# A change to a kernel

A Trainium2 kernel in Tile for eight cores. Each change is traced through the code before it is run; then its result is given, and at the end why.

## The inputs

From the reference program:

~~~python
D_MODEL = 1024
BATCH = 1
SEQ = 256
DEPTH = 2
CHUNK = 64
MIX_WIDTH = D_MODEL
N_MIXERS = 4
GROUP_WIDTH = MIX_WIDTH // N_MIXERS
POOL_WINDOWS = (2, 4, 8, 16)
POOL_GROUP = GROUP_WIDTH // len(POOL_WINDOWS)
SGU_HEADS = 4
SGU_BLOCK = 128
SGU_HEAD_DIM = GROUP_WIDTH // SGU_HEADS
LRU_BLOCKS = 4
LRU_BLOCK_DIM = GROUP_WIDTH // LRU_BLOCKS
CONV_WIDTH = 4
LRU_C = 8.0
HGRN_HEADS = 4
HGRN_HEAD_DIM = GROUP_WIDTH // HGRN_HEADS
N_IN_SLICES = 9
IN_WIDTH = N_IN_SLICES * GROUP_WIDTH
D_FF = 7 * D_MODEL // 2
N_EXPERTS = 8
TOP_K = 2
N_DENSE = (DEPTH + 1) // 2
N_MOE = DEPTH // 2
EPS = 1e-6
MIN_FORGET = 1e-30
kernel_name = 'hybrid_stream_block'
~~~

## The kernel

This version passes the check below. Parts that the changes do not touch are left out, as marked.

~~~python
import numpy as np
import ml_dtypes
import concourse.bass as bass
import concourse.tile as tile
from concourse import mybir
from concourse.dve_ops import TENSOR_MUL_SAT
BF = mybir.dt.bfloat16
F32 = mybir.dt.float32
AF = mybir.ActivationFunctionType
OP = mybir.AluOpType
G8 = [list(range(8))]
H4 = ("core_a", "core_b")
A8 = ("core_a", "core_b", "hbm")
EPS = 1e-6
def input_shard_spec():
    return {
        "w_mod": (None, None, A8),
        "b_mod": (None, A8),
        "w_out": (None, None, A8),
        "pool_w": (None, H4, None, None),
        "pool_scale": (None, H4),
        "sgu_ws": (None, H4, None, None),
# ... lines 23 to 38 left out
def _tables():
    bf = ml_dtypes.bfloat16
    ident = np.eye(128, dtype=np.float32)
# ... lines 42 to 52 left out
    for L in (1, 2, 4, 8):
        lv.append((s // (2 * L) == t // (2 * L)) & (s % (2 * L) < L) & (t % (2 * L) >= L))
    for i, m in enumerate(lv):
        m6[:, i, :] = np.tile(m.astype(np.float32), (4, 1))
# ... lines 57 to 59 left out
    t = np.arange(128)[None, :]
    qm = np.zeros((128, 4, 32), np.float32)
    for p in range(128):
        qm[p, p // 32, :] = 1.0
    tri = (s <= t).astype(np.float32)
    blk = (s // 64 == t // 64).astype(np.float32) / 256.0
    sel = np.zeros((128, 128), np.float32)
    sel[np.arange(128), np.arange(128)] = 1.0
    dup = np.concatenate([np.eye(64), np.eye(64)], 1)
    dup = np.concatenate([dup, dup], 0)
    iot = np.tile(np.arange(1, 257, dtype=np.float32)[None, :], (128, 1))
    consts = np.concatenate(
        [ident, m6.reshape(128, -1), qm.reshape(128, -1), tri, blk, dup, iot], axis=1
    )
    return consts.astype(bf), pool.astype(bf)
def kernel(tc, ins, outs):
    nc = tc.nc
    V, S, PE, GP, SP = nc.vector, nc.scalar, nc.tensor, nc.gpsimd, nc.sync
    ET = mybir.EngineType
# ... lines 79 to 82 left out
    NB = 14
    I32 = mybir.dt.int32
    with tc.sbuf_pool(name="cst", bufs=1) as cst, tc.sbuf_pool(name="wk", bufs=1) as wk, \
            tc.sbuf_pool(name="wt", bufs=1) as wp, tc.psum_pool(name="ps", bufs=8) as pp, \
            tc.manual_schedule(engines={ET.Activation, ET.PE, ET.DVE, ET.Pool}):
        def ps():
            return pp.tile([128, 512], F32, name="ps", tag="ps")
        def psb():
            return pp.tile([128, 1024], BF, name="psb", tag="ps")
        def t_(name, shape, dt=F32, pool=wk, **kw):
            return pool.tile(shape, dt, name=name, tag=kw.pop("tag", name), **kw)
        def c_(name, shape, dt=BF):
            return cst.tile(shape, dt, name=name, tag=name)
        gate = [None]
        def ld(out_, in_):
            d = SP.dma_start(out=out_, in_=in_)
            if gate[0] is not None:
                tc.add_manual_dep(d.ins, gate[0].ins.name,
                                  mybir.DependencyInfo(mybir.DependencyClass.Sync, mybir.DependencyReason.DATA),
                                  reason="pace the weight loads")
            return d
        def wtile(name, shape):
            return wp.tile(shape, BF, name=name, tag="mw", bufs=NB)
        def load_mod(l):
            v = ins["w_mod"][l].rearrange("(k p) n -> p k n", p=128)
            w = [wtile(f"wm{l}{q}", [128, 8, 384]) for q in range(2)]
            for q in range(2):
                ld(w[q][:], v[:, :, q * 384:(q + 1) * 384])
            return w
        S.preload_act_table_set("exp_and_others")
        xt = t_("xt", [128, 2, 1024], BF, tag="yg")
        SP.dma_start(out=xt[:], in_=ins["x"][0].rearrange("(b p) d -> p b d", p=128))
        c8 = c_("c8", [8, 128])
        GP.dma_start(out=c8[:], in_=ins["c"][0].rearrange("(k p) -> k p", p=128))
        con = c_("con", [128, cnp.shape[1]])
        S.dma_start(out=con[:, 0:128], in_=ctab[:, 0:128])
        vrow, prow = c_("vrow", [52, 128]), c_("prow", [34, 128])
        GP.memset(prow[:], 0.0)
        S.dma_start(out=vrow[0:12, :], in_=ins["b_mod"][:, :].rearrange("l (m p) -> (l m) p", p=128))
        S.dma_start(out=vrow[12:28, :], in_=ins["norm_mix"][:, :].rearrange("l (k p) -> (l k) p", p=128))
        S.dma_start(out=vrow[28:44, :], in_=ins["norm_ffn"][:, :].rearrange("l (k p) -> (l k) p", p=128))
        S.dma_start(out=vrow[44:52, :], in_=ins["norm_final"][:].rearrange("(k p) -> k p", p=128))
        wm0 = load_mod(0)
        for m, nme in enumerate(("pool_out_norm", "sgu_out_norm", "lru_out_norm", "hgrn_out_norm")):
            SP.dma_start(out=prow[(m // 2) * 8:(m // 2) * 8 + 8, (m % 2) * 64:(m % 2) * 64 + 64], in_=ins[nme][:, :].rearrange("l (h q) -> (l h) q", q=64))
        SP.dma_start(out=prow[16:24, 0:64], in_=ins["conv_w"][:, :, :].rearrange("l k c -> (l k) c"))
        SP.dma_start(out=prow[26:28, 0:64], in_=ins["lru_ba"][:, :])
        SP.dma_start(out=prow[26:28, 64:128], in_=ins["lru_bx"][:, :])
        SP.dma_start(out=prow[28:30, 0:64], in_=ins["lru_lambda"][:, :])
        SP.dma_start(out=prow[30:32, 0:64], in_=ins["pool_scale"][:, :])
        for hf in range(2):
            SP.dma_start(out=prow[24:26, hf * 64:hf * 64 + 64], in_=ins["conv_b"][:, :])
            SP.dma_start(out=prow[32:34, hf * 64:hf * 64 + 64], in_=ins["hgrn_gamma"][:, :])
        o = 0
        views = []
        for n in (128, 160, 128, 128, 128, 128, 256):
            views.append(con[:, o:o + n])
            o += n
        ident, m5, qm, tri, blk, dup, iot = views
        m5 = m5.rearrange("p (l t) -> p l t", l=5)
        qm = qm.rearrange("p (q t) -> p q t", q=4)
        sp_pid = SP.partition_id()
        sp_h = SP.snap(sp_pid // 2)
        v_pid = V.partition_id()
        v_h = V.snap(v_pid // 2)
        v_j = V.snap(v_pid % 2)
        FS = (5, 6, 3, 8, 4, 1)
        def load_wf(l, wf=None, parts=range(6)):
            wf = wf or wtile(f"wf{l}", [128, 8, 384])
            v = ins["w_in"][l].rearrange("(k p) n -> p k n", p=128)
            for i in parts:
                ld(wf[:, :, i * 64:(i + 1) * 64], v[:, :, bass.ds(FS[i] * 256 + sp_h * 64, 64)])
            return wf
        def load_wtk(l):
            wtk = wtile(f"wtk{l}", [128, 8, 384])
            v = ins["w_in"][l].rearrange("(k p) n -> p k n", p=128)
            ld(wtk[:, :, 0:256], v[:, :, 512:768])
            ld(wtk[:, :, 256:320], v[:, :, bass.ds(sp_h * 64, 64)])
            ld(wtk[:, :, 320:384], v[:, :, bass.ds(7 * 256 + sp_h * 64, 64)])
            return wtk
        def load_wout(l):
            w = t_("wo", [128, 8, 128], BF)
            v = ins["w_out"][l].rearrange("(m h q) n -> m q h n", m=4, q=64)
            for m in range(4):
                ld(w[(m % 2) * 64:(m % 2) * 64 + 64, m // 2::2, :], v[m])
            return w
        wf0 = load_wf(0, None, range(0, 3))
        wtk0 = wtile("wtk0", [128, 8, 384])
        win = [(wf0, wtk0), None]
        def small(eng, tl, src):
            eng.dma_start(out=tl, in_=src)
        wax, ws = c_("wax", [64, 2, 128]), c_("ws", [128, 2, 128])
        small(GP, wax[:, :, 0:64], ins["lru_wa"][:, 0].rearrange("l i j -> i l j"))
        small(GP, wax[:, :, 64:128], ins["lru_wx"][:, 0].rearrange("l i j -> i l j"))
        small(GP, ws[:], ins["sgu_ws"][:, 0].rearrange("l t s -> t l s"))
        pw, sgb = c_("pw", [64, 2, 64]), c_("sgb", [1, 2, 128])
        gain, pm = c_("gain", [128, 2, 8]), c_("pm", [128, 2, 256])
        rw, rb = c_("rw", [128, 8, 8]), c_("rb", [1, 8])
        wo = [None, None]
        def later_loads():
            v = ins["w_in"][0].rearrange("(k p) n -> p k n", p=128)
            load_wf(0, wf0, range(3, 6))
            ld(con[:, 128:], ctab[:, 128:])
            ld(wtk0[:, :, 0:256], v[:, :, 512:768])
            ld(wtk0[:, :, 256:320], v[:, :, bass.ds(sp_h * 64, 64)])
            ld(wtk0[:, :, 320:384], v[:, :, bass.ds(7 * 256 + sp_h * 64, 64)])
            ld(pm[:], ptab[bass.ds(sp_h, 1)].rearrange("o p b t -> p (o b) t"))
            ld(pw[:], ins["pool_w"][:, 0].rearrange("l i j -> i l j"))
            ld(sgb[:], ins["sgu_b"][:, 0:1].rearrange("l o t -> o l t"))
        ones, ones64, RS1, xpad = c_("ones", [128, 128]), c_("ones64", [128, 64]), c_("RS1", [128, 256]), c_("xpad", [64, 259])
        zt = c_("zt", [128, 128])
        V.memset(ones[:], 1.0)
        V.memset(ones64[:], 1.0 / 64)
        V.memset(RS1[64:128, :], 1.0)
        V.memset(xpad[:, 0:3], 0.0)
        V.memset(zt[:], 0.0)
        wz = c_("wz", [128, 512])
        V.memset(wz[:], 0.0)
        one32 = c_("one32", [1, 128], F32)
        V.memset(one32[:], 1.0)
        id32 = c_("id32", [128, 128], F32)
        V.tensor_copy(id32[:], ident)
        PM = {}
        for L in (1, 2, 4, 8, 16, 32, 64):
            PM[L] = c_(f"PM{L}", [128, 2, 128], F32)
            GP.memset(PM[L][:], 1.0)
        def warm(n):
            p_ = ps()
            for _ in range(n):
                PE.matmul(p_[:], wz[:, 0:128], wz[:], start=True, stop=True)
        def rsq(dst, src, tmp):
            S.activation(tmp, src, AF.Ln, bias=EPS)
            S.activation(dst, tmp, AF.Exp, scale=-0.5)
        def sil2(dst, th, x):
            V.scalar_tensor_tensor(dst, th, 1.0, x, OP.add, OP.mult)
        xall = t_("xall", [128, 8, 130])
        xall = xall[:].bitcast(BF)
        for q in range(2):
            p_ = psb()
            for kk in range(4):
                for b in range(2):
                    k = q * 4 + kk
                    PE.transpose(p_[:, kk * 256 + b * 128: kk * 256 + (b + 1) * 128], xt[:, b, k * 128:(k + 1) * 128], ident)
            V.tensor_copy(xall[:, q * 4:(q + 1) * 4, 0:256], p_[:].rearrange("p (k t) -> p k t", k=4))
        ssx = c_("ssx", [128, 2], F32)
        for b in range(2):
            junk = wk.tile([128, 1024], BF, name="junk", tag="sq")
            S.activation(junk[:], xt[:, b, :], AF.Square, accum_out=ssx[:, b:b + 1])
        cps = psb()
        PE.transpose(cps[:, 0:8], c8[:], ident[0:8, 0:8])
        cth = c_("cth", [128, 8], F32)
        S.activation(cth[:], cps[:, 0:8], AF.Tanh, scale=0.5)
        cact = c_("cact", [128, 8])
        sil2(cact[:], cth[:], cps[:, 0:8])
        S.preload_act_table_set("natural_log_exp_and_others")
        def collective(dst, src, **kw):
            with tc.collective(replica_groups=G8, shared_outs=[dst], sems=1) as cc:
                (r,) = cc.sems
                n = cc.remote_dma_broadcast_einops(dst, src, remote_sem=r, **kw)
                cc.wait_inc(r, n, acquire=[dst])
        def reduce_own(part, tag, meanwhile=None):
            got = t_("got" + tag, [128, 8, 256], BF, tag=tag)
            collective(got[:], part[:], rearrange="R p S t -> S p R t")
            if meanwhile is not None:
                meanwhile()
            p_ = ps()
            for r in range(8):
                PE.matmul(p_[:, 0:256], ident, got[:, r, :], start=(r == 0), stop=(r == 7))
            return p_
        mo_gate = []
        def do_mod(l, w):
            mp = ps()
            for m in range(6):
                for k in range(8):
                    PE.matmul(mp[:, m:m + 1], w[m // 3][:, k, (m % 3) * 128:(m % 3) * 128 + 128], cact[:, k:k + 1], start=(k == 0), stop=(k == 7))
            mo = c_(f"mo{l}", [128, 6], F32)
            mg = V.scalar_tensor_tensor(mo[:], mp[:, 0:6], 0.5, bmod[:, l, :], OP.mult, OP.add)
            mc = c_(f"mc{l}", [128, 8, 6], F32)
            mo_gate.append(mg)
            collective(mc[:], mo[:], repeat="R p m -> S p R m")
            return mc
        def mod_cols(l, mc):
            mcf = mc[:].rearrange("p r m -> p (r m)")
            gc = c_(f"gc{l}", [128, 2, 8], F32)
            V.scalar_tensor_tensor(gc[:, 0, :], mcf[:, 8:16], 1.0, nmix[:, l, :], OP.add, OP.mult)
            shb = c_(f"shb{l}", [128, 2, 8])
            V.tensor_copy(shb[:, 0, :], mcf[:, 0:8])
            i_ = V.tensor_copy(shb[:, 1, :], mcf[:, 24:32])
            V.scalar_tensor_tensor(gc[:, 1, :], mcf[:, 32:40], 1.0, nffn[:, l, :], OP.add, OP.mult)
            go = c_(f"go{l}", [128, 2], F32)
            V.tensor_copy(go[:, 0:1], mcf[:, bass.ds(v_pid + 16, 1)])
            V.tensor_copy(go[:, 1:2], mcf[:, bass.ds(v_pid + 40, 1)])
            return mcf, gc, shb, go, i_
        xown = c_("xown", [128, 256], F32)
        V.tensor_copy(xown[:], xall[:, bass.ds(v_pid, 1), 0:256].rearrange("p o t -> p (o t)"))
        wsT = c_("wsT", [128, 2, 128])
        cdg = c_("cdg", [64, 2, 4, 128])
        vcf, pcf, baxh = c_("vcf", [128, 52], F32), c_("pcf", [128, 34], F32), c_("baxh", [128, 2], F32)
        bmod = vcf[:, 0:12].rearrange("p (l m) -> p l m", l=2)
        nmix = vcf[:, 12:28].rearrange("p (l k) -> p l k", l=2)
        nffn = vcf[:, 28:44].rearrange("p (l k) -> p l k", l=2)
        nfin = vcf[:, 44:52]
        cvwf = pcf[0:64, 16:24].rearrange("p (l k) -> p l k", l=2)
        cvbf, lam, pscf, gam = pcf[:, 24:26], pcf[0:64, 28:30], pcf[0:64, 30:32], pcf[:, 32:34]
        lamf, la, c2, c16 = (c_(n, [64, 2], F32) for n in ("lamf", "la", "c2", "c16"))
        lbt, hc = c_("lbt", [128, 1], F32), c_("hc", [128, 4], F32)
        def derive_params():
            p_ = psb()
            PE.transpose(p_[:, 0:34], prow[:], ident[0:34, 0:34])
            V.tensor_copy(pcf[:], p_[:, 0:34])
            V.tensor_copy(gain[:].rearrange("p l (h a) -> p a l h", a=2), p_[:, 0:16].rearrange("p (a l h) -> p a l h", a=2, l=2))
            V.tensor_scalar(baxh[:], pcf[:, 26:28], 0.5, None, OP.mult)
        def derive_taps(l):
            for k in range(4):
                GP.tensor_scalar(cdg[:, l, k, :], dup[0:64, :], cvwf[:, l, k:k + 1], None, OP.mult)
        def derive_ws():
            for l in range(2):
                p_ = psb()
                PE.transpose(p_[:, 0:128], ws[:, l, :], ident)
                V.tensor_mul(wsT[:, l, :], p_[:, 0:128], tri)
        def derive_tanh():
            V.tensor_sub(lbt[:], gam[:, 1:2], gam[:, 0:1])
            S.activation(lbt[:], lbt[:], AF.Tanh, scale=0.5)
            V.tensor_scalar(hc[:, 0:1], lbt[:], -0.25, 0.25, OP.mult, OP.add)
            V.tensor_scalar(hc[:, 1:2], lbt[:], 0.25, 0.75, OP.mult, OP.add)
            V.tensor_scalar(hc[:, 2:3], lbt[:], 0.125, -0.125, OP.mult, OP.add)
            V.tensor_scalar(hc[:, 3:4], lbt[:], -0.125, 0.125, OP.mult, OP.add)
        def derive_log():
            V.scalar_tensor_tensor(la[:], lam, -1.0, lam, OP.mult, OP.min)
            S.activation(la[:], la[:], AF.Exp)
            S.activation(la[:], la[:], AF.Ln, bias=1.0)
            V.tensor_scalar(lamf[:], lam, 0.0, None, OP.min)
            V.tensor_sub(c2[:], lamf[:], la[:])
            V.tensor_scalar(c2[:], c2[:], 4.0, None, OP.mult)
            V.tensor_scalar(c16[:], c2[:], 2.0, None, OP.mult)
        def norm(ss):
            ln = wk.tile([128, 2], F32, name="nln", tag="nln", bufs=2)
            rs = wk.tile([128, 2], F32, name="nrs", tag="nrs", bufs=2)
            si = wk.tile([128, 2], BF, name="nsi", tag="nsi", bufs=2)
            S.activation(ln[:], ss, AF.Ln, scale=1.0 / 1024, bias=EPS)
            S.activation(rs[:], ln[:], AF.Exp, scale=-0.5)
            S.activation(si[:], ln[:], AF.Exp, scale=0.5)
            return rs, si
        def token_ss(xa):
            ss = wk.tile([128, 2], F32, name="nss", tag="nss", bufs=2)
            i_ = V.tensor_reduce(ss[:], xa[:, :, 256:260].bitcast(F32).rearrange("p r b -> p b r"), mybir.AxisListType.X, OP.add)
            return ss[:]
        def split_r(rs):
            rh = wk.tile([128, 2, 2], BF, name="nrh", tag="nrh", bufs=2)
            V.tensor_copy(rh[:, 0, :], rs[:])
            V.tensor_sub(rh[:, 1, :], rs[:], rh[:, 0, :])
            return rh
        def spread_r(rh):
            p_ = ps()
            for b in range(2):
                for i in range(2):
                    PE.matmul(p_[:, b * 128:(b + 1) * 128], rh[:, i, b:b + 1].to_broadcast([128, 128]), ident, start=(i == 0), stop=(i == 1))
            R_ = t_("R_", [128, 256])
            V.tensor_copy(R_[:], p_[:, 0:256])
            return R_
        def spread_s(si):
            p_ = ps()
            for b in range(2):
                PE.matmul(p_[0:1, b * 128:(b + 1) * 128], si[:, b:b + 1], ident, start=True, stop=True)
            srow = t_("srow", [1, 256], BF)
            S.copy(srow[:], p_[0:1, 0:256])
            return srow
        p_ = psb()
        PE.transpose(p_[:, 0:52], vrow[:], ident[0:52, 0:52])
        V.tensor_copy(vcf[:], p_[:, 0:52])
        mod = [None, None]
        mc0 = do_mod(0, wm0)
        gate[0] = mo_gate[0]
        later_loads()
        rs0, _si = norm(ssx[:])
        R0 = spread_r(split_r(rs0))
        R0b = t_("R0b", [128, 256], BF)
        S.copy(R0b[:], R0[:])
        xr0 = t_("xr0", [128, 8, 256], BF, tag="ys")
        for k in range(8):
            V.tensor_mul(xr0[:, k, :], xall[:, k, 0:256], R0b[:])
        derive_params()
        warm(10)
        derive_log()
        derive_taps(0)
        mod[0] = mod_cols(0, mc0)
        def gained(xa, g):
            xg = t_("xg", [128, 8, 256], BF)
            for k in range(8):
                V.tensor_scalar(xg[:, k, :], xa[:, k, 0:256], g[:, k:k + 1], None, OP.mult)
            return xg
        def bias_rows(sh, ws_):
            rows = []
            for i, w in enumerate(ws_):
                n = w.shape[2]
                p_ = ps()
                for k in range(8):
                    PE.matmul(p_[0:1, 0:n], sh[:, k:k + 1], w[:, k, :], start=(k == 0), stop=(k == 7))
                r_ = wk.tile([1, n], BF, name="brow", tag=f"brow{i}", bufs=1)
                S.copy(r_[:], p_[0:1, 0:n])
                rows.append(r_)
            return rows
        def share(psrc, g, at_x=None):
            xs_ = t_("xs", [128, 130])
            xs = xs_[:].bitcast(BF)
            V.scalar_tensor_tensor(xs[:, 0:256], psrc, g, xown[:], OP.mult, OP.add)
            sqx = t_("sqx", [128, 256], BF)
            V.tensor_mul(sqx[:], xs[:, 0:256], xs[:, 0:256])
            p_ = ps()
            for b in range(2):
                PE.matmul(p_[:, b:b + 1], sqx[:, b * 128:(b + 1) * 128], ones[:, 0:1], start=True, stop=True)
            gate[0] = V.tensor_copy(xs[:, 256:260].bitcast(F32), p_[:, 0:2])
            xa = t_("xall", [128, 8, 130])
            collective(xa[:], xs_[:], repeat="R p t -> S p R t")
            xa = xa[:].bitcast(BF)
            V.scalar_tensor_tensor(xown[:], psrc, g, xown[:], OP.mult, OP.add)
            if at_x is not None:
                at_x()
            warm(8)
            return xa
        moe = []
        def load_moe(cnt_):
            for _ in range(cnt_):
                i = len(moe)
                if i < 14:
                    w = wtile(f"mw{i}", [128, 2, 8, 256])
                    e, q = i // 7, i % 7
                    for n, nme in enumerate(("moe_w1", "moe_w3")):
                        ld(w[:, n], ins[nme][0, e].rearrange("(k p) n -> p k n", p=128)[:, :, q * 256:(q + 1) * 256])
                else:
                    w = wtile(f"mw{i}", [128, 14, 256])
                    q, e = (i - 14) // 2, (i - 14) % 2
# ... lines 415 to 417 left out
        def mixers(l, xa, ss, at_y=None, at_x=None, fill=lambda: None, filled=None):
            wf, wtk = win[l]
            mcf, gc, shb, go, _ = mod[l]
            if l == 0:
                xg = t_("xg", [128, 8, 256], BF)
                for k in range(8):
                    V.tensor_scalar(xg[:, k, :], xr0[:, k, :], gc[:, 0, k:k + 1], mcf[:, k:k + 1], OP.mult, OP.add)
            else:
                rs, si = norm(ss)
                xg = t_("xg", [128, 8, 256], BF)
                rh = None
                for k in range(8):
                    if k == 4:
                        rh = split_r(rs)
                    V.tensor_scalar(xg[:, k, :], xa[:, k, 0:256], gc[:, 0, k:k + 1], None, OP.mult)
            def feat(c0):
                p_ = ps()
                for k in range(8):
                    PE.matmul(p_[:, 0:256], wf[:, k, c0:c0 + 128], xg[:, k, :], start=(k == 0), stop=(l == 0 and k == 7))
                return p_
            def feat_bias(p_, c0):
                if l:
                    PE.matmul(p_[:, 0:256], brow[0][0:1, c0:c0 + 128], srow[0:1, :], start=False, stop=True)
            def toks(p_, b, ks):
                for k in ks:
                    PE.matmul(p_[:, 0:384], xg[:, k, b * 128:(b + 1) * 128], wtk[:, k, :], start=(k == 0), stop=(l == 0 and k == 7))
                if l and ks[-1] == 7:
                    PE.matmul(p_[:, 0:384], srow[0:1, b * 128:(b + 1) * 128], brow[1][0:1, :], start=False, stop=True)
            psC = feat(0)
            if l:
                srow = spread_s(si)
                R = spread_r(rh)
# ... lines 450 to 463 left out
            else:
                for w in (1, 0):
                    for b in range(2):
                        S.activation(thH[b * 64:b * 64 + 64, w, :], psC[w * 64:w * 64 + 64, b * 128:(b + 1) * 128], AF.Tanh, scale=0.5)
                V.tensor_copy(xpad[:, 3:259], psB[0:64, 0:256])
                for b in range(2):
                    sil2(Qr[b * 64:b * 64 + 64, :], thH[b * 64:b * 64 + 64, 0, :], psC[0:64, b * 128:(b + 1) * 128])
            Fp = t_("Fp", [128, 256])
            if l == 0:
                V.tensor_scalar(Fp[:, 0:128], thH[:, 1, :], 0.5, 0.5, OP.mult, OP.add)
            else:
                V.tensor_scalar(Fp[:, 0:128], thH[:, 1, :], hc[:, 0:1], hc[:, 1:2], OP.mult, OP.add)
            V.tensor_scalar(Fp[:, 0:128], Fp[:, 0:128], 1e-30, None, OP.max)
            P = {1: Fp[:, 0:128]}
            off, L = 128, 1
            def pm_fill(L):
                n = 64 // L
                pv = P[L].rearrange("p (n s) -> p n s", s=2)
                kv = PM[L][:, 0, :].rearrange("p (n s l) -> p n s l", s=2, l=L)
                qv = PM[L][:, 1, :].rearrange("p (n s l) -> p n s l", s=2, l=L)
                GP.tensor_copy(kv[:, :, 0, :], pv[:, :, 1:2].to_broadcast([128, n, L]))
                GP.tensor_copy(qv[:, :, 1, :], pv[:, :, 0:1].to_broadcast([128, n, L]))
            pm_fill(1)
            KQ = wk.tile([128, 2, 128], F32, name="KQ", tag="KQ", bufs=5)
            between = [lambda: V.tensor_mul(KQ[:, 1, :], Qr[:], P[1]),
                       lambda: V.tensor_scalar(KQ[:, 0, :], P[1], -0.5, 0.5, OP.mult, OP.add)]
            while L < 64:
                n = 64 // L
# ... lines 492 to 499 left out
            wos = t_("wos", [128, 8, 128], BF)
            GP.tensor_mul(wos[:], wo[l][:], gain[:, l, :].unsqueeze(2).to_broadcast([128, 8, 128]))
            if l:
                vg = t_("vg", [128, 256])
                V.tensor_mul(vg[64:128, :], psB[64:128, 0:256], R[64:128, :])
            psA = feat(256)
            feat_bias(psA, 256)
            psT = [ps(), ps()]
            toks(psT[0], 0, range(0, 2))
            psX = ps()
            for k in range(4):
                PE.matmul(psX[:, 0:256], cdg[:, l, k, :], xpad[:, k:k + 256], start=(k == 0), stop=(k == 3))
            toks(psT[0], 0, range(2, 8))
            xc2 = t_("xc2", [128, 256])
            xcb = t_("xcb", [64, 256], BF)
            S.activation(xcb[:], psX[0:64, 0:256], AF.Identity, bias=cvbf[0:64, l:l + 1])
            S.activation(xc2[64:128, :], psX[64:128, 0:256], AF.Identity, bias=cvbf[64:128, l:l + 1])
            thg = t_("thg", [128, 256])
            S.activation(thg[64:128, :], vg[64:128, :] if l else psB[64:128, 0:256], AF.Tanh, scale=0.5)
            psG = ps()
            PE.matmul(psG[:, 0:256], wax[:, l, :], xcb[:], start=True, stop=True)
            thG = t_("thG", [128, 256])
            S.activation(thG[:], psG[:, 0:256], AF.Tanh, scale=0.5, bias=baxh[:, l:l + 1])
            aa = t_("aa", [64, 256])
            S.activation(aa[:], thG[0:64, :], AF.Exp, scale=c2[:, l:l + 1], bias=c2[:, l:l + 1])
            st = t_("st", [64, 256])
            S.activation(st[:], thG[0:64, :], AF.Exp, scale=c16[:, l:l + 1], bias=c16[:, l:l + 1])
            S.preload_act_table_set("gelu_apprx_tanh_and_others")
            psS = [ps(), ps()]
            def diag(idx, Kt, Qt):
                for b in range(2):
                    for qd in range(4):
                        c0 = qd * 32
                        PE.matmul(psS[b][c0:c0 + 32, idx * 32:idx * 32 + 32], Kt[b * 64:b * 64 + 64, c0:c0 + 32],
                                  Qt[b * 64:b * 64 + 64, c0:c0 + 32], start=True, stop=True)
            def off_blocks(L, KQ):
                for b in range(2):
                    for c0 in range(0, 128, 2 * L):
                        PE.matmul(psS[b][c0:c0 + L, 256 + c0 + L:256 + c0 + 2 * L], KQ[b * 64:b * 64 + 64, 0, c0:c0 + L],
                                  KQ[b * 64:b * 64 + 64, 1, c0 + L:c0 + 2 * L], start=True, stop=True)
            def up(L):
                nk = wk.tile([128, 2, 128], F32, name="KQ", tag="KQ", bufs=5)
                V.tensor_mul(nk[:], KQ[:], PM[L][:])
                return nk
            for b in range(2):
                PE.matmul(psS[b][:, 256:384], zt[b * 64:b * 64 + 64, :], zt[b * 64:b * 64 + 64, :], start=True, stop=True)
            diag(0, KQ[:, 0, :], Qr)
            diag(1, KQ[:, 0, :], KQ[:, 1, :])
            KQ = up(1)
            toks(psT[1], 1, range(0, 3))
            diag(2, KQ[:, 0, :], KQ[:, 1, :])
            KQ = up(2)
            toks(psT[1], 1, range(3, 6))
            uu = t_("uu", [128, 256])
            if l:
# ... lines 555 to 557 left out
            tok = t_("tok", [128, 2, 128], BF)
            S.activation(vf[:, 0, :], psT[0][:, 0:256], AF.Gelu_apprx_tanh, scale=rs[:, 0:1] if l else 1.0)
            S.activation(tok[:, 0, :], psT[0][:, 256:384], AF.Copy, scale=rs[:, 0:1] if l else 1.0)
            S.activation(uu[:], vA[:] if l else psA[:, 0:256], AF.Gelu_apprx_tanh)
            diag(3, KQ[:, 0, :], KQ[:, 1, :])
            KQ = up(4)
            toks(psT[1], 1, range(6, 8))
            S.activation(vf[:, 1, :], psT[1][:, 0:256], AF.Gelu_apprx_tanh, scale=rs[:, 1:2] if l else 1.0)
            S.activation(tok[:, 1, :], psT[1][:, 256:384], AF.Copy, scale=rs[:, 1:2] if l else 1.0)
            diag(4, KQ[:, 0, :], KQ[:, 1, :])
            KQ = up(8)
            off_blocks(16, KQ)
            KQ = up(16)
            off_blocks(32, KQ)
            KQ = up(32)
            off_blocks(64, KQ)
            Sf = t_("Sf", [128, 2, 128], BF)
            for b in range(2):
                S.copy(Sf[:, b, :], psS[b][:, 256:384])
            S.preload_act_table_set("natural_log_exp_and_others")
            gx = t_("gx", [64, 256])
            sil2(gx[:], thG[64:128, :], xc2[64:128, :])
            sm = t_("sm", [128, 2, 5, 32])
            for b in range(2):
                V.tensor_mul(sm[:, b], psS[b][:, 0:160].rearrange("p (l t) -> p l t", l=5), m5)
            Kx, Qx = t_("Kx", [64, 128]), t_("Qx", [64, 128])
            V.tensor_mul(Qx[:], KQ[64:128, 1, :], PM[64][64:128, 1, :])
            V.tensor_mul(Kx[:], KQ[0:64, 0, :], PM[64][0:64, 0, :])
            for _ in range(3):
                fill()
            ps3 = ps()
            PE.matmul(ps3[:, 0:128], Kx[:], Qx[:], start=True, stop=True)
            sr = t_("sr", [128, 2, 32])
            V.tensor_reduce(sr[:], sm[:].rearrange("p b l t -> p b t l"), mybir.AxisListType.X, OP.add)
            Sd = t_("Sd", [128, 2, 4, 32], BF)
            V.tensor_mul(Sd[:], qm.unsqueeze(1).to_broadcast([128, 2, 4, 32]), sr[:].unsqueeze(2).to_broadcast([128, 2, 4, 32]))
            s3 = t_("s3", [128, 128], BF)
            V.tensor_copy(s3[:], ps3[:, 0:128])
            V.tensor_scalar(st[:], st[:], 1.0, 1.0, OP.min, OP.subtract)
            psD = ps()
            for b in range(2):
                PE.matmul(psD[0:64, 0:256], tok[:, b, 0:64], pm[:, b, :], start=(b == 0), stop=(b == 1))
            psO = ps()
            for b in range(2):
                oo = psO[64:128, b * 128:(b + 1) * 128]
                vt = tok[:, b, 64:128]
                PE.matmul(oo, vt, Sd[:, b].rearrange("p q t -> p (q t)"), start=True, stop=False)
                PE.matmul(oo, vt, Sf[:, b, :], start=False, stop=(b == 0))
                if b == 1:
                    PE.matmul(oo, tok[:, 0, 64:128], s3[:], start=False, stop=True)
            mv = t_("mv", [128, 2, 2])
            for b in range(2):
                bs = wk.tile([128, 6], F32, name="bs", tag="bs", bufs=2)
                V.bn_stats(bs[:], vf[:, b, :])
                V.bn_aggr(mv[:, b, :], bs[:])
            dT = t_("dT", [64, 256], BF)
            V.tensor_copy(dT[:], psD[0:64, 0:256])
            sqo = t_("sqo", [128, 256], BF)
            S.activation(sqo[64:128, :], psO[64:128, 0:256], AF.Square)
            S.activation(st[:], st[:], AF.Ln, scale=-0.25, bias=1e-37)
            S.activation(st[:], st[:], AF.Exp, scale=0.5)
            rsq(mv[:, :, 1], mv[:, :, 1], mv[:, :, 1])
            psN = ps()
            PE.matmul(psN[64:128, 0:256], ones64[64:128, :], sqo[64:128, :], start=True, stop=True)
            rso = t_("rso", [128, 256])
            rsq(rso[64:128, :], psN[64:128, 0:256], rso[64:128, :])
            psP = ps()
            PE.matmul(psP[0:64, 0:256], pw[:, l, :], dT[:], start=True, stop=True)
            y2 = t_("y2", [128, 2, 256], BF)
            S.activation(y2[0:64, 0, :], psP[0:64, 0:256], AF.Copy, scale=pscf[:, l:l + 1])
            og = t_("og", [128, 256])
            sil2(og[64:128, :], thg[64:128, :], vg[64:128, :] if l else psB[64:128, 0:256])
            V.scalar_tensor_tensor(og[64:128, :], psO[64:128, 0:256], 0.5, og[64:128, :], OP.mult, OP.mult)
            if l == 0:
                derive_ws()
            V.tensor_mul(gx[:], gx[:], st[:])
            hh = t_("hh", [64, 256])
            V.tensor_tensor_scan(hh[:], aa[:], gx[:], 0.0, OP.mult, OP.add)
            GP.tensor_mul(y2[0:64, 1, :], uu[0:64, :], hh[:])
            for _ in range(3):
                fill()
            vn = t_("vn", [128, 2, 64], BF)
            psZ = ps()
            for b in range(2):
                V.tensor_scalar(vn[:, b, :], vf[:, b, bass.ds(v_h * 64, 64)], mv[:, b, 0:1], mv[:, b, 1:2], OP.subtract, OP.mult)
                zz = psZ[64:128, b * 128:(b + 1) * 128]
                PE.matmul(zz, ones[0:1, 0:64], sgb[:, l, :], start=True, stop=False)
                PE.matmul(zz, vn[:, b, :], wsT[:, l, :], start=False, stop=True)
            V.tensor_mul(y2[64:128, 1, :], og[64:128, :], rso[64:128, :])
            V.tensor_mul(y2[64:128, 0, :], uu[64:128, :], psZ[64:128, 0:256])
            ysd = t_("ysd", [128, 256], BF)
            gate[0] = V.tensor_copy(ysd[:], y2[:, bass.ds(v_j, 1), :].rearrange("p o t -> p (o t)"))
            if l == 0:
                ld(f2[:], ins["ffn_w2"][0].rearrange("(f p) n -> p f n", p=112))
                load_moe(1)
            else:
                load_moe(2)
            yg = t_("yg", [128, 8, 256], BF)
            collective(yg[:], ysd[:], repeat="R p t -> S p R t")
            if filled is not None:
                filled()
            if l == 0:
                derive_taps(1)
            after = at_y() if at_y is not None else None
            warm(6 if l == 0 else 9)
            sq = t_("sq", [128, 8, 256], BF)
            V.tensor_mul(sq[:, 0:8:2, :], yg[:, 0:8:2, :], yg[:, 0:8:2, :])
            S.activation(sq[0:64, 1:8:2, :], yg[0:64, 1:8:2, :], AF.Square)
            if after is not None:
                after()
            RS0 = t_("RS0", [128, 256], BF)
            for j in range(2):
                p_ = ps()
                if j == 0:
# ... lines 672 to 674 left out
                    rsq(RS0[:], p_[:, 0:256], rl[:])
                else:
                    for hh_ in range(4):
                        PE.matmul(p_[0:64, 0:256], blk[0:64, 0:64], sq[0:64, 2 * hh_ + 1, :], start=(hh_ == 0), stop=(hh_ == 3))
# ... lines 679 to 681 left out
            psY = ps()
            for i_, r0 in enumerate((0, 4, 1, 5)):
                rv_ = (RS0 if r0 % 2 == 0 else RS1)
                V.tensor_mul(ys[:, r0:r0 + 3:2, :], yg[:, r0:r0 + 3:2, :], rv_[:].unsqueeze(1).to_broadcast([128, 2, 256]))
                for r in (r0, r0 + 2):
                    PE.matmul(psY[:, 0:256], wos[:, r, :], ys[:, r, :], start=(i_ == 0 and r == r0), stop=(i_ == 3 and r != r0))
            return share(psY[:, 0:256], go[:, 0:1], at_x)
        def reduce_share(part, go, at_rs, at_x):
            p_ = reduce_own(part, "sq", at_rs)
            return share(p_[:, 0:256], go[:, 1:2], at_x)
        wm1 = load_mod(1)
        wo[0] = load_wout(0)
        f1t, f3t = wtile("f1", [128, 3600]), wtile("f3", [128, 3600])
        for w in (f1t, f3t):
            GP.memset(w[:, 3584:3600], 0.0)
        f1, f3 = (w[:, 0:3584].rearrange("p (k n) -> p k n", k=8) for w in (f1t, f3t))
        f2 = wtile("f2", [112, 4, 1024])
# ... lines 699 to 703 left out
        def fb_fill():
            if not fb:
                fb.extend([ps(), 0])
            p_, n = fb
            i, f = n // 4, n % 4
            for k in range(8):
                PE.matmul(p_[:, n:n + 1], (f1t, f3t)[i][:, k * 448 + f * 112:k * 448 + f * 112 + 128], mod[0][2][:, 1, k:k + 1], start=(k == 0), stop=(k == 7))
            fb[1] += 1
        fbc = c_("fbc", [112, 8], F32)
        def at_y0():
            fb_fill()
            while fb[1] < 8:
                fb_fill()
            return lambda: V.tensor_copy(fbc[:], fb[0][0:112, 0:8])
        def mod_fill():
            if "mp" not in late:
                late["mp"], late["m"] = ps(), 0
            m = late["m"]
            if m == 6:
                return
            for k in range(8):
                PE.matmul(late["mp"][:, m:m + 1], wm1[m // 3][:, k, (m % 3) * 128:(m % 3) * 128 + 128], cact[:, k:k + 1], start=(k == 0), stop=(k == 7))
            late["m"] = m + 1
        def mod_send():
            mo = c_("mo1", [128, 6], F32)
            V.scalar_tensor_tensor(mo[:], late["mp"][:, 0:6], 0.5, bmod[:, 1, :], OP.mult, OP.add)
            late["mc"] = c_("mc1", [128, 8, 6], F32)
            collective(late["mc"][:], mo[:], repeat="R p m -> S p R m")
        xa = mixers(0, xall, ssx[:], at_y=at_y0, fill=mod_fill, filled=mod_send)
# ... lines 733 to 744 left out
        R = None
        pf = []
        for f in range(4):
# ... lines 748 to 752 left out
            if f == 0:
                R = spread_r(rh)
            vv = wk.tile([112, 2, 256], BF, name="vv", tag="vv", bufs=2)
            V.tensor_mul(vv[:], p_[0:112, :].rearrange("p (i t) -> p i t", i=2), R[0:112, 0:256].unsqueeze(1).to_broadcast([112, 2, 256]))
            s_ = wk.tile([112, 256], BF, name="sil", tag="sil", bufs=2)
# ... lines 758 to 791 left out
        def at_rs():
            brow[:] = bias_rows(mod[1][2][:, 0, :], win[1])
        xa = reduce_share(part, go, at_rs, prep_router)
        ss = token_ss(xa)
        load_moe(5)
        xa = mixers(1, xa, ss)
# ... lines 798 to 817 left out
        def turn_x(b):
            p_ = psb()
            for k in range(8):
                PE.transpose(p_[:, k * 128:(k + 1) * 128], xa[:, k, b * 128:(b + 1) * 128], ident)
            pt.append(p_)
# ... lines 823 to 837 left out
        def onehot(e):
            for b in range(2):
                V.tensor_scalar(Pm[:, e, b, :], iot, rk[:, b, e:e + 1], None, OP.is_equal)
        rpe, rs_, rv, rx = [], [], [], []
        def counts(e, which):
            for eng, lst in which:
                n_ = eng.value_load(cnt[0:1, e:e + 1], min_val=1, max_val=256)
                r_ = eng.shape_register(e)
                eng.move_shape([r_], [[(1, n_)]])
                lst.append(r_)
        hg = [t_("hg0", [128, 8, 256], BF, tag="xg"), t_("hg1", [128, 8, 256], BF, tag="ys")]
        def gather(e):
            for k in range(8):
                p_ = ps()
                for b in range(2):
                    PE.matmul(p_[:, 0:256].shape_from_register(rpe[e]), xtok[:, b, k * 128:(k + 1) * 128], Pm[:, e, b, :].shape_from_register(rpe[e]), start=(b == 0), stop=(b == 1))
                if k % 2:
                    S.activation(hg[e][:, k, :].shape_from_register(rs_[e]), p_[:, 0:256].shape_from_register(rs_[e]), AF.Identity, scale=gc[:, 1, k:k + 1], bias=mcf[:, 24 + k:25 + k])
                else:
                    V.tensor_scalar(hg[e][:, k, :].shape_from_register(rv[e]), p_[:, 0:256].shape_from_register(rv[e]), gc[:, 1, k:k + 1], mcf[:, 24 + k:25 + k], OP.mult, OP.add)
# ... lines 858 to 884 left out
        for e in range(2):
            for f in range(14):
# ... lines 887 to 891 left out
                s_ = wk.tile([128, 256], BF, name="silm", tag="silm", bufs=2)
# ... lines 893 to 910 left out
        def stage2(dp):
            for e in range(2):
                w = moe[14 + dp * 2 + e]
                for d in (2 * dp, 2 * dp + 1):
                    p_ = ps()
                    for f in range(14):
                        PE.matmul(p_[:, 0:256].shape_from_register(rpe[e]), w[:, f, (d % 2) * 128:(d % 2) * 128 + 128],
                                  hid[f][:, e, :].shape_from_register(rpe[e]), start=(f == 0), stop=(f == 13))
                    if d % 2:
                        V.tensor_copy(yf[e][:, d, :].shape_from_register(rv[e]), p_[:, 0:256].shape_from_register(rv[e]))
                    else:
                        S.activation(yf[e][:, d, :].shape_from_register(rs_[e]), p_[:, 0:256].shape_from_register(rs_[e]), AF.Copy)
        def turn(dp):
            p_ = psb()
            yt = t_(f"yt{dp}", [128, 2, 4, 128], BF, tag=("hid0", "wos")[dp % 2])
            for i in range(2):
                for eh in range(4):
                    c0 = (i * 4 + eh) * 128
                    PE.transpose(p_[:, c0:c0 + 128], yf[eh // 2][:, 2 * dp + i, (eh % 2) * 128:(eh % 2) * 128 + 128], ident)
            V.tensor_copy(yt[:, 0], p_[:, 0:512].rearrange("p (h t) -> p h t", h=4))
            S.copy(yt[:, 1], p_[:, 512:1024].rearrange("p (h t) -> p h t", h=4))
            return yt
        def scatter(dp, yt):
            p_ = ps()
            for i in range(2):
                for n, eh in enumerate((0, 2, 1, 3)):
                    e, hf = eh // 2, eh % 2
                    o_, c_m = p_[:, i * 256:(i + 1) * 256], Cm[:, e, hf, :]
                    if hf:
                        o_, c_m = o_.shape_from_register(rx[e]), c_m.shape_from_register(rx[e])
                    PE.matmul(o_, yt[:, i, eh, :], c_m, start=(n == 0), stop=(n == 3))
            (V.tensor_copy if dp % 2 else S.copy)(part[:, 2 * dp:2 * dp + 2, :], p_[:].rearrange("p (k t) -> p k t", k=2))
# ... lines 943 to 967 left out
        xa = t_("xall", [128, 8, 130])
        collective(xa[:], xs_[:], repeat="R p t -> S p R t")
        xa = xa[:].bitcast(BF)
# ... lines 971 to 979 left out
~~~

## The check

Each version is built for the chip and then run in the instruction-level simulator with its race detector on. The run must end, and the outputs must be finite and agree with the reference within bounds. A version can fail by a data race, a semaphore race, a deadlock, NaN or inf, wrong values, a read of memory that it has not written, or a refusal by the build. The simulator fills memory that was never written with NaN and refuses most reads of bytes that still belong to an earlier tile. Tile gives a tile its slot at its first write; tiles of one tag take their slots in the order in which the code first writes them, while other ready work may be reordered; a deadlock over slots is found when the kernel is built. The race detector takes semaphore waits and drains, with what follows from them, as order. Queue order serves between TensorE's matmuls and transposes, except in the row-tile case below; on another engine it does not order a compute instruction's write after an earlier compute instruction's read, whatever the distance. It also counts as data races, when nothing orders them, two engines on one PSUM bank and 32-partition quadrant, reads included; two matmuls from different row tiles of one tiling mode into one bank and quadrant; and two Pool instructions in which different Q7 cores both read or both write the same 16 partitions, the cores being counted from each operand's start partition. A wait on an engine's compute instruction covers its earlier compute instructions. Most reads of SBUF or PSUM bytes last written under another tensor's name are refused, padding included.

## Change 1, to the kernel above

~~~diff
--- before.py
+++ after.py
@@ -103,11 +103,13 @@
             return d
         def wtile(name, shape):
             return wp.tile(shape, BF, name=name, tag="mw", bufs=NB)
-        def load_mod(l):
+        def load_mod(l, mid=None):
             v = ins["w_mod"][l].rearrange("(k p) n -> p k n", p=128)
             w = [wtile(f"wm{l}{q}", [128, 8, 384]) for q in range(2)]
             for q in range(2):
                 ld(w[q][:], v[:, :, q * 384:(q + 1) * 384])
+                if mid is not None and q == 0:
+                    mid()
             return w
         S.preload_act_table_set("exp_and_others")
         xt = t_("xt", [128, 2, 1024], BF, tag="yg")
@@ -118,21 +120,12 @@
         S.dma_start(out=con[:, 0:128], in_=ctab[:, 0:128])
         vrow, prow = c_("vrow", [52, 128]), c_("prow", [34, 128])
         GP.memset(prow[:], 0.0)
-        S.dma_start(out=vrow[0:12, :], in_=ins["b_mod"][:, :].rearrange("l (m p) -> (l m) p", p=128))
-        S.dma_start(out=vrow[12:28, :], in_=ins["norm_mix"][:, :].rearrange("l (k p) -> (l k) p", p=128))
-        S.dma_start(out=vrow[28:44, :], in_=ins["norm_ffn"][:, :].rearrange("l (k p) -> (l k) p", p=128))
-        S.dma_start(out=vrow[44:52, :], in_=ins["norm_final"][:].rearrange("(k p) -> k p", p=128))
-        wm0 = load_mod(0)
-        for m, nme in enumerate(("pool_out_norm", "sgu_out_norm", "lru_out_norm", "hgrn_out_norm")):
-            SP.dma_start(out=prow[(m // 2) * 8:(m // 2) * 8 + 8, (m % 2) * 64:(m % 2) * 64 + 64], in_=ins[nme][:, :].rearrange("l (h q) -> (l h) q", q=64))
-        SP.dma_start(out=prow[16:24, 0:64], in_=ins["conv_w"][:, :, :].rearrange("l k c -> (l k) c"))
-        SP.dma_start(out=prow[26:28, 0:64], in_=ins["lru_ba"][:, :])
-        SP.dma_start(out=prow[26:28, 64:128], in_=ins["lru_bx"][:, :])
-        SP.dma_start(out=prow[28:30, 0:64], in_=ins["lru_lambda"][:, :])
-        SP.dma_start(out=prow[30:32, 0:64], in_=ins["pool_scale"][:, :])
-        for hf in range(2):
-            SP.dma_start(out=prow[24:26, hf * 64:hf * 64 + 64], in_=ins["conv_b"][:, :])
-            SP.dma_start(out=prow[32:34, hf * 64:hf * 64 + 64], in_=ins["hgrn_gamma"][:, :])
+        def vrows():
+            SP.dma_start(out=vrow[0:12, :], in_=ins["b_mod"][:, :].rearrange("l (m p) -> (l m) p", p=128))
+            SP.dma_start(out=vrow[12:28, :], in_=ins["norm_mix"][:, :].rearrange("l (k p) -> (l k) p", p=128))
+            SP.dma_start(out=vrow[28:44, :], in_=ins["norm_ffn"][:, :].rearrange("l (k p) -> (l k) p", p=128))
+            SP.dma_start(out=vrow[44:52, :], in_=ins["norm_final"][:].rearrange("(k p) -> k p", p=128))
+        wm0 = load_mod(0, lambda: vrows())
         o = 0
         views = []
         for n in (128, 160, 128, 128, 128, 128, 256):
@@ -167,6 +160,16 @@
                 ld(w[(m % 2) * 64:(m % 2) * 64 + 64, m // 2::2, :], v[m])
             return w
         wf0 = load_wf(0, None, range(0, 3))
+        SP.dma_start(out=prow[16:24, 0:64], in_=ins["conv_w"][:, :, :].rearrange("l k c -> (l k) c"))
+        SP.dma_start(out=prow[26:28, 0:64], in_=ins["lru_ba"][:, :])
+        SP.dma_start(out=prow[26:28, 64:128], in_=ins["lru_bx"][:, :])
+        SP.dma_start(out=prow[28:30, 0:64], in_=ins["lru_lambda"][:, :])
+        SP.dma_start(out=prow[30:32, 0:64], in_=ins["pool_scale"][:, :])
+        for hf in range(2):
+            SP.dma_start(out=prow[24:26, hf * 64:hf * 64 + 64], in_=ins["conv_b"][:, :])
+            SP.dma_start(out=prow[32:34, hf * 64:hf * 64 + 64], in_=ins["hgrn_gamma"][:, :])
+        for m, nme in enumerate(("pool_out_norm", "sgu_out_norm", "lru_out_norm", "hgrn_out_norm")):
+            GP.dma_start(out=prow[(m // 2) * 8:(m // 2) * 8 + 8, (m % 2) * 64:(m % 2) * 64 + 64], in_=ins[nme][:, :].rearrange("l (h q) -> (l h) q", q=64))
         wtk0 = wtile("wtk0", [128, 8, 384])
         win = [(wf0, wtk0), None]
         def small(eng, tl, src):
@@ -202,10 +205,6 @@
         V.memset(one32[:], 1.0)
         id32 = c_("id32", [128, 128], F32)
         V.tensor_copy(id32[:], ident)
-        PM = {}
-        for L in (1, 2, 4, 8, 16, 32, 64):
-            PM[L] = c_(f"PM{L}", [128, 2, 128], F32)
-            GP.memset(PM[L][:], 1.0)
         def warm(n):
             p_ = ps()
             for _ in range(n):
@@ -294,7 +293,7 @@
             V.tensor_scalar(baxh[:], pcf[:, 26:28], 0.5, None, OP.mult)
         def derive_taps(l):
             for k in range(4):
-                GP.tensor_scalar(cdg[:, l, k, :], dup[0:64, :], cvwf[:, l, k:k + 1], None, OP.mult)
+                GP.tensor_scalar(cdg[:, l, k, :].rearrange("p (a c) -> p a c", a=2), ident[0:64, 0:64].unsqueeze(1).to_broadcast([64, 2, 64]), cvwf[:, l, k:k + 1], None, OP.mult)
         def derive_ws():
             for l in range(2):
                 p_ = psb()
@@ -353,6 +352,10 @@
         mod = [None, None]
         mc0 = do_mod(0, wm0)
         gate[0] = mo_gate[0]
+        PM = {}
+        for L in (1, 2, 4, 8, 16, 32, 64):
+            PM[L] = c_(f"PM{L}", [128, 2, 128], F32)
+            GP.memset(PM[L][:], 1.0)
         later_loads()
         rs0, _si = norm(ssx[:])
         R0 = spread_r(split_r(rs0))
@@ -365,6 +368,7 @@
         warm(10)
         derive_log()
         derive_taps(0)
+        derive_taps(1)
         mod[0] = mod_cols(0, mc0)
         def gained(xa, g):
             xg = t_("xg", [128, 8, 256], BF)
@@ -525,24 +529,24 @@
             st = t_("st", [64, 256])
             S.activation(st[:], thG[0:64, :], AF.Exp, scale=c16[:, l:l + 1], bias=c16[:, l:l + 1])
             S.preload_act_table_set("gelu_apprx_tanh_and_others")
-            psS = [ps(), ps()]
+            psS, psF = ps(), ps()
             def diag(idx, Kt, Qt):
                 for b in range(2):
                     for qd in range(4):
                         c0 = qd * 32
-                        PE.matmul(psS[b][c0:c0 + 32, idx * 32:idx * 32 + 32], Kt[b * 64:b * 64 + 64, c0:c0 + 32],
+                        PE.matmul(psS[c0:c0 + 32, b * 160 + idx * 32:b * 160 + idx * 32 + 32], Kt[b * 64:b * 64 + 64, c0:c0 + 32],
                                   Qt[b * 64:b * 64 + 64, c0:c0 + 32], start=True, stop=True)
             def off_blocks(L, KQ):
                 for b in range(2):
                     for c0 in range(0, 128, 2 * L):
-                        PE.matmul(psS[b][c0:c0 + L, 256 + c0 + L:256 + c0 + 2 * L], KQ[b * 64:b * 64 + 64, 0, c0:c0 + L],
+                        PE.matmul(psF[c0:c0 + L, b * 128 + c0 + L:b * 128 + c0 + 2 * L], KQ[b * 64:b * 64 + 64, 0, c0:c0 + L],
                                   KQ[b * 64:b * 64 + 64, 1, c0 + L:c0 + 2 * L], start=True, stop=True)
             def up(L):
                 nk = wk.tile([128, 2, 128], F32, name="KQ", tag="KQ", bufs=5)
                 V.tensor_mul(nk[:], KQ[:], PM[L][:])
                 return nk
             for b in range(2):
-                PE.matmul(psS[b][:, 256:384], zt[b * 64:b * 64 + 64, :], zt[b * 64:b * 64 + 64, :], start=True, stop=True)
+                PE.matmul(psF[:, b * 128:(b + 1) * 128], zt[b * 64:b * 64 + 64, :], zt[b * 64:b * 64 + 64, :], start=True, stop=True)
             diag(0, KQ[:, 0, :], Qr)
             diag(1, KQ[:, 0, :], KQ[:, 1, :])
             KQ = up(1)
@@ -565,21 +569,27 @@
             S.activation(vf[:, 1, :], psT[1][:, 0:256], AF.Gelu_apprx_tanh, scale=rs[:, 1:2] if l else 1.0)
             S.activation(tok[:, 1, :], psT[1][:, 256:384], AF.Copy, scale=rs[:, 1:2] if l else 1.0)
             diag(4, KQ[:, 0, :], KQ[:, 1, :])
+            og = t_("og", [128, 256])
+            sil2(og[64:128, :], thg[64:128, :], vg[64:128, :] if l else psB[64:128, 0:256])
             KQ = up(8)
             off_blocks(16, KQ)
             KQ = up(16)
             off_blocks(32, KQ)
+            sm = t_("sm", [128, 2, 5, 32])
+            V.tensor_mul(sm[:], psS[:, 0:320].rearrange("p (b l t) -> p b l t", b=2, l=5), m5.unsqueeze(1).to_broadcast([128, 2, 5, 32]))
             KQ = up(32)
+            sr = t_("sr", [128, 2, 32])
+            V.tensor_reduce(sr[:], sm[:].rearrange("p b l t -> p b t l"), mybir.AxisListType.X, OP.add)
+            Sd = t_("Sd", [128, 2, 4, 32], BF)
+            V.tensor_mul(Sd[:], qm.unsqueeze(1).to_broadcast([128, 2, 4, 32]), sr[:].unsqueeze(2).to_broadcast([128, 2, 4, 32]))
+            gx = t_("gx", [64, 256])
+            sil2(gx[:], thG[64:128, :], xc2[64:128, :])
+            V.tensor_scalar(st[:], st[:], 1.0, 1.0, OP.min, OP.subtract)
             off_blocks(64, KQ)
             Sf = t_("Sf", [128, 2, 128], BF)
             for b in range(2):
-                S.copy(Sf[:, b, :], psS[b][:, 256:384])
+                S.copy(Sf[:, b, :], psF[:, b * 128:(b + 1) * 128])
             S.preload_act_table_set("natural_log_exp_and_others")
-            gx = t_("gx", [64, 256])
-            sil2(gx[:], thG[64:128, :], xc2[64:128, :])
-            sm = t_("sm", [128, 2, 5, 32])
-            for b in range(2):
-                V.tensor_mul(sm[:, b], psS[b][:, 0:160].rearrange("p (l t) -> p l t", l=5), m5)
             Kx, Qx = t_("Kx", [64, 128]), t_("Qx", [64, 128])
             V.tensor_mul(Qx[:], KQ[64:128, 1, :], PM[64][64:128, 1, :])
             V.tensor_mul(Kx[:], KQ[0:64, 0, :], PM[64][0:64, 0, :])
@@ -587,13 +597,9 @@
                 fill()
             ps3 = ps()
             PE.matmul(ps3[:, 0:128], Kx[:], Qx[:], start=True, stop=True)
-            sr = t_("sr", [128, 2, 32])
-            V.tensor_reduce(sr[:], sm[:].rearrange("p b l t -> p b t l"), mybir.AxisListType.X, OP.add)
-            Sd = t_("Sd", [128, 2, 4, 32], BF)
-            V.tensor_mul(Sd[:], qm.unsqueeze(1).to_broadcast([128, 2, 4, 32]), sr[:].unsqueeze(2).to_broadcast([128, 2, 4, 32]))
             s3 = t_("s3", [128, 128], BF)
             V.tensor_copy(s3[:], ps3[:, 0:128])
-            V.tensor_scalar(st[:], st[:], 1.0, 1.0, OP.min, OP.subtract)
+            y2 = t_("y2", [128, 2, 256], BF)
             psD = ps()
             for b in range(2):
                 PE.matmul(psD[0:64, 0:256], tok[:, b, 0:64], pm[:, b, :], start=(b == 0), stop=(b == 1))
@@ -605,6 +611,8 @@
                 PE.matmul(oo, vt, Sf[:, b, :], start=False, stop=(b == 0))
                 if b == 1:
                     PE.matmul(oo, tok[:, 0, 64:128], s3[:], start=False, stop=True)
+            if l == 0:
+                derive_ws()
             mv = t_("mv", [128, 2, 2])
             for b in range(2):
                 bs = wk.tile([128, 6], F32, name="bs", tag="bs", bufs=2)
@@ -623,13 +631,8 @@
             rsq(rso[64:128, :], psN[64:128, 0:256], rso[64:128, :])
             psP = ps()
             PE.matmul(psP[0:64, 0:256], pw[:, l, :], dT[:], start=True, stop=True)
-            y2 = t_("y2", [128, 2, 256], BF)
             S.activation(y2[0:64, 0, :], psP[0:64, 0:256], AF.Copy, scale=pscf[:, l:l + 1])
-            og = t_("og", [128, 256])
-            sil2(og[64:128, :], thg[64:128, :], vg[64:128, :] if l else psB[64:128, 0:256])
             V.scalar_tensor_tensor(og[64:128, :], psO[64:128, 0:256], 0.5, og[64:128, :], OP.mult, OP.mult)
-            if l == 0:
-                derive_ws()
             V.tensor_mul(gx[:], gx[:], st[:])
             hh = t_("hh", [64, 256])
             V.tensor_tensor_scan(hh[:], aa[:], gx[:], 0.0, OP.mult, OP.add)
@@ -656,8 +659,6 @@
             collective(yg[:], ysd[:], repeat="R p t -> S p R t")
             if filled is not None:
                 filled()
-            if l == 0:
-                derive_taps(1)
             after = at_y() if at_y is not None else None
             warm(6 if l == 0 else 9)
             sq = t_("sq", [128, 8, 256], BF)
~~~

### Trace

1. The diff, in order.
 - `load_mod` gains a `mid` callback after q == 0. The `vrow` loads move from the ScalarE queue to the SP queue through `vrows`.
 - The `prow` loads move after `load_wf(0, None, range(0, 3))`. The four norm loads go to the Pool queue.
 - The `PM` memsets move after `do_mod`.
 - `derive_taps` reads `ident[0:64, 0:64]` broadcast to [64, 2, 64] instead of `dup`. `derive_taps(1)` moves to the start.
 - `psS = [ps(), ps()]` becomes `psS, psF = ps(), ps()`: diagonals in `psS` at column b*160 + idx*32, off-diagonals in `psF` at column b*128.
 - `og`, `sm`, `sr`, `Sd` and the first `st` op move earlier on VectorE, `gx` only in the text. `y2` is only named earlier.
 - `derive_ws` moves to after the `psO` matmuls.

2. `vrow` and `prow`. Do all rows still get bytes before the transposes? `vrow` gets rows 0:12, 12:28, 28:44 and 44:52, all 52, and its `PE.transpose(p_[:, 0:52], vrow[:], ...)` is written later. `prow` is zeroed by `GP.memset(prow[:], 0.0)` before any of its loads. Rows 0:16, 16:24, 24:26, 26:28, 28:30, 30:32 and 32:34 are loaded as before, ahead of `derive_params()` in the code. The tiles and the names are unchanged, and Tile derives the semaphores from these accesses. `gate[0]` is None at this point, and these loads do not go through `ld` in any case.

3. `PM`. Who reads it first? `pm_fill(1)` writes it and `up` reads it, both inside `mixers`, which is called far below. The memsets precede `later_loads()` and that call. Tile derives the wait of `pm_fill` on the memsets from these accesses to `PM`, and every one of these writes starts at partition 0 and spans 128 partitions, so core k meets only its own 16.

4. `derive_taps`. For l = 0, k = 0 the output `cdg[:, 0, 0, :]` is [64, 128], viewed as [64, 2, 64]. The input is the 64 x 64 identity repeated twice. `dup[0:64]` was `np.concatenate([np.eye(64), np.eye(64)], 1)`, so the values are the same. The operands are SBUF, legal for Pool. `cvwf` is a view of `pcf`, written by `derive_params()` before both calls. For l = 1 the columns `cvwf[:, 1, k]` are rows 20:24 of `prow`, also loaded by then.

5. `diag` with the new `psS`. By hand, idx = 0:
 - b = 0, qd = 0: output `psS[0:32, 0:32]`, operands `Kt[0:64, 0:32]` and `Qt[0:64, 0:32]`.
 - b = 0, qd = 3: output `psS[96:128, 0:32]`, operands from partitions 0:64.
 - b = 1, qd = 0: output `psS[0:32, 160:192]`, operands `Kt[64:128, 0:32]`.
 - b = 1, qd = 3: output `psS[96:128, 160:192]`, operands from 64:128.
 For idx = 4, b = 1 the columns are 288:320, so 320 of 512 fp32 are used and nothing overlaps. The bytes are disjoint; is the bank shared by row tiles?

6. By the Trainium skill's TensorE page, the row position of a tile follows the partition at which the operands start in SBUF, and the column position follows the output's start partition. With K = 64, b = 0 is the row tile at 0 and b = 1 the row tile at 64. Both have a 32-column output, so the tiling mode is the same. Before, b chose the bank: `psS[b]`. Now (row 0, quadrant 0) and (row 64, quadrant 0) write one bank and one quadrant.

7. Does anything separate them? In `diag` the b = 0 group of four is followed directly by the b = 1 group, with no other engine between. Their inputs `KQ` and `Qr` are ready for both halves, so b = 1 needs no new wait that could stand behind the completion of b = 0. The skill's PSUM page states that different row tiles may not access one PSUM bank at the same time, that software must synchronise them, and that two such writes from one tiling mode into one bank and quadrant raise the collision error; disjoint columns do not help. Tile gives two TensorE instructions queue order only, and the check does not accept that across row tiles.

8. The same in `psF`. The zeroing matmul for b = 0 uses `zt[0:64]` and writes `psF[:, 0:128]`. For b = 1 it uses `zt[64:128]` and writes `psF[:, 128:256]`: all four quadrants, one bank, row tiles 0 and 64, back to back. These come before the first `diag` in the code, so this pair is the first. `off_blocks(64, KQ)` continues it: b = 0 writes `psF[0:64, 64:128]` and b = 1 `psF[0:64, 192:256]`.

9. Is the accumulation state harmed as well? Every one of these has `start=True`. A later `start` clears the written bits of the bank's quadrants and leaves the data, and no matmul without `start` follows into `psS` or `psF`. The values alone would stay right if the writes did not collide.

10. The `sm` read. `psS[:, 0:320]` as (b 2, l 5, t 32) matches b*160 + l*32 + t. `m5` broadcast over b is [128, 2, 5, 32]. One PSUM input on VectorE is legal. It comes after `diag(4)`, and Tile supplies the wait on PE. Meanwhile `off_blocks` writes the other bank.

11. Early `og`, `gx` and `st`. `thg`, `psB` or `vg`, `thG`, `xc2` and `st` are all written earlier in the text, and the two `Exp` activations are done with `st` before its VectorE op. `Sd` needs `sr`, which precedes it.

12. `derive_ws` takes two `ps` slots after `psO`. Held then: `psD`, `psO`, and `late["mp"]` in layer 0. `psS`, `psF`, `ps3`, `psT` and `psB` have their readers earlier on ScalarE or VectorE, so the slots come free and no cycle shows. `wsT` is first read by the `psZ` matmuls, later. `ws` and `tri` do not depend on the moved lines.

13. Weighing. The loads, taps and moved VectorE work close. The merge of the two halves into one bank does not: the `zt` pair into `psF`, then every `diag`, puts row tiles 0 and 64 of one mode into the same bank and quadrant with nothing between them. This holds on every schedule, already in layer 0, and nothing earlier fails. The forecast is a data race on PSUM.

Verdict before the run: it fails with a data race (chance of passing: 4 in 100).

### Result

The version failed with a data race.

~~~text
concourse.bass_interp.WorkerRaceCondition: Worker process crashed during simulation: 1 (exit code 1), 2 (exit code 1), 3 (exit code 1), 4 (exit code 1), 5 (exit code 1), 6 (exit code 1), 7 (exit code 1), 8 (exit code 1)
Worker 1 raised bass_rust.PsumBankConflict: PSUM bank conflict (core 0): PE WRITE(ps_494) and the earlier PE WRITE(ps_494) both use PSUM bank 4, partitions 0-31, and nothing orders them: the earlier instruction is PE instruction #238 and engine PE is only synchronized with PE instructions through #222. PSUM collision: two Tensor Engine matmuls from different row tiles (stationary operands at SBUF partitions 0 and 64, tiling mode 64x128) write the same PSUM bank quadrant (partitions 0-127 and 0-127) without ordering. The PE array runs different row tiles of one tiling mode concurrently; on trn2 [cut]
Prior Instruction I-495 :  PE Matmult out=[dt.float32@ps_494_set:[[512, 128], [1, 128]]] in=[dt.bfloat16@zt_163_set:[[128, 64], [1, 128]], dt.bfloat16@zt_163_set:[[128, 64], [1, 128]]] start_tensor_calc=True stop_tensor_calc=True tile_size=(64, 128) tile_position=(0, 0) ldweights=False  layer=timed_kernel
Current Instruction I-496 :  PE Matmult out=[dt.float32@ps_494_set+128:[[512, 128], [1, 128]]] in=[dt.bfloat16@zt_163_set+8192:[[128, 64], [1, 128]], dt.bfloat16@zt_163_set+8192:[[128, 64], [1, 128]]] start_tensor_calc=True stop_tensor_calc=True tile_size=(64, 128) tile_position=(64, 0) ldweights=False  layer=timed_kernel
Prior Instruction Traceback:
File "kernel.py", line 733, in kernel
xa = mixers(0, xall, ssx[:], at_y=at_y0, fill=mod_fill, filled=mod_send)
File "kernel.py", line 549, in mixers
PE.matmul(psF[:, b * 128:(b + 1) * 128], zt[b * 64:b * 64 + 64, :], zt[b * 64:b * 64 + 64, :], start=True, stop=True)
~~~

## Trying a fix

Step 8 of the trace found this: PE instruction #238 is the `zt` matmul from partition 0, I-496 the one from 64, both into `ps_494`, which is `psF`, bank 4. Steps 5 to 7 cover `diag`. The bank has to follow `b` again.

~~~diff
--- before.py
+++ after.py
@@ -530,15 +530,15 @@
             S.activation(st[:], thG[0:64, :], AF.Exp, scale=c16[:, l:l + 1], bias=c16[:, l:l + 1])
             S.preload_act_table_set("gelu_apprx_tanh_and_others")
-            psS, psF = ps(), ps()
+            psS = [ps(), ps()]
             def diag(idx, Kt, Qt):
                 for b in range(2):
                     for qd in range(4):
                         c0 = qd * 32
-                        PE.matmul(psS[c0:c0 + 32, b * 160 + idx * 32:b * 160 + idx * 32 + 32], Kt[b * 64:b * 64 + 64, c0:c0 + 32],
+                        PE.matmul(psS[b][c0:c0 + 32, idx * 32:idx * 32 + 32], Kt[b * 64:b * 64 + 64, c0:c0 + 32],
                                   Qt[b * 64:b * 64 + 64, c0:c0 + 32], start=True, stop=True)
             def off_blocks(L, KQ):
                 for b in range(2):
                     for c0 in range(0, 128, 2 * L):
-                        PE.matmul(psF[c0:c0 + L, b * 128 + c0 + L:b * 128 + c0 + 2 * L], KQ[b * 64:b * 64 + 64, 0, c0:c0 + L],
+                        PE.matmul(psS[b][c0:c0 + L, 256 + c0 + L:256 + c0 + 2 * L], KQ[b * 64:b * 64 + 64, 0, c0:c0 + L],
                                   KQ[b * 64:b * 64 + 64, 1, c0 + L:c0 + 2 * L], start=True, stop=True)
             def up(L):
@@ -547,5 +547,5 @@
                 return nk
             for b in range(2):
-                PE.matmul(psF[:, b * 128:(b + 1) * 128], zt[b * 64:b * 64 + 64, :], zt[b * 64:b * 64 + 64, :], start=True, stop=True)
+                PE.matmul(psS[b][:, 256:384], zt[b * 64:b * 64 + 64, :], zt[b * 64:b * 64 + 64, :], start=True, stop=True)
             diag(0, KQ[:, 0, :], Qr)
             diag(1, KQ[:, 0, :], KQ[:, 1, :])
@@ -577,5 +577,6 @@
             off_blocks(32, KQ)
             sm = t_("sm", [128, 2, 5, 32])
-            V.tensor_mul(sm[:], psS[:, 0:320].rearrange("p (b l t) -> p b l t", b=2, l=5), m5.unsqueeze(1).to_broadcast([128, 2, 5, 32]))
+            for b in range(2):
+                V.tensor_mul(sm[:, b], psS[b][:, 0:160].rearrange("p (l t) -> p l t", l=5), m5)
             KQ = up(32)
             sr = t_("sr", [128, 2, 32])
@@ -589,5 +590,5 @@
             Sf = t_("Sf", [128, 2, 128], BF)
             for b in range(2):
-                S.copy(Sf[:, b, :], psF[:, b * 128:(b + 1) * 128])
+                S.copy(Sf[:, b, :], psS[b][:, 256:384])
             S.preload_act_table_set("natural_log_exp_and_others")
             Kx, Qx = t_("Kx", [64, 128]), t_("Qx", [64, 128])
~~~

Each bank now receives one row tile only, and still two slots of `ps` are taken. The new risk is the early `sm` read beside off-diagonal writes in the same bank. Tile makes it wait for `off_blocks(32)`, and `off_blocks(64)` needs `up(32)`, which follows the read on VectorE. No wait points backwards in the code. The moved loads and `derive_ws` remain untested, so a hidden second fault is possible but unlikely. Chance of passing: 86 in 100.

The patched version passed the check.

The run confirms the split by `b`, and that no second fault stood behind the first in the simulator; no chip ran it. The patch cures the fault and keeps the moved loads, taps, `PM` memsets and VectorE work. It gives up the separate off-diagonal bank and the single `sm` product: by Tile's bank tracking, the `sm` reads now wait for `off_blocks(32)`. No run tested a moved hunk alone.

## Why change 1 failed

The rule that decides the case, stated by the message and by the Trainium skill's PSUM page: two row tiles of one tiling mode may not write one bank and quadrant unordered. What protected these lines before was the index in `psS[b]`, which gave each half its own bank. A chip would be harmed: the skill page reports error 1004 for such writes at four or more fp32 columns per matmul, and the `zt` pair has 128.

The trace in hindsight. Step 8 decided it by naming the `zt` pair into `psF` as the first conflict; steps 6 and 7 supply the rule. One clause of step 11 is false: of the two `Exp` activations before the moved `st` op, only the second writes `st` and the first writes `aa`; the order it concludes still holds. The pass of the patched version settles the moved loads, taps, `PM` memsets, `derive_ws` and early VectorE work together for the simulator, since none of them was moved back; only the `sm` product was split again into one `V.tensor_mul` per half. The collision in `diag` and `off_blocks` with a shared bank was not run: the failing run stopped at the `zt` pair. Step 12 rested partly on left-out lines for the `ps` tiles in use, and its slot count was only sketched.

To carry over. When PSUM outputs are packed into fewer banks, list the SBUF start partitions of the operands of the matmuls that now share a bank and quadrant: starts 0 and 64 with K = 64 are different row tiles, and disjoint columns do not separate them. Within one tiling mode such a pair needs different banks or quadrants, or a wait or an explicit drain that orders the second write behind the completion of the first.
